# A change to a kernel

A Trainium2 kernel in Tile. Each change is traced through the code before it is run; then its result is given, and at the end why.

## The inputs

From the reference program:

~~~python
D_MODEL = 2048
BATCH = 1
SEQ = 256
DEPTH = 1
HEAD_DIM = 64
Q_CHUNK = 128
A_CONFIGS = ((128, 1), (512, 4), (2048, 16))
N_A_GROUPS = len(A_CONFIGS)
A_HEADS_PER_GROUP = 4
A_HEADS = N_A_GROUPS * A_HEADS_PER_GROUP
A_BLOCK = 128
B_HEADS = 8
MOBA_BLOCK = 256
MOBA_TOPK = 3
C_KV_HEADS = 3
C_GROUP = 4
C_HEADS = C_KV_HEADS * C_GROUP
CMP_STRIDE = 16
CMP_LEN = 2 * CMP_STRIDE
CMP_HIDDEN = 128
SLC_BLOCK = 64
SLC_TOPN = 16
WIN = 512
FORCE_SCORE = 1e9
N_HEADS = A_HEADS + B_HEADS + C_HEADS
MIX_WIDTH = N_HEADS * HEAD_DIM
A_WIDTH = 3 * A_HEADS * HEAD_DIM
B_WIDTH = 3 * B_HEADS * HEAD_DIM
C_Q_WIDTH = C_HEADS * HEAD_DIM
C_KV_WIDTH = 6 * C_KV_HEADS * HEAD_DIM
C_GATE_WIDTH = 3 * C_HEADS
IN_WIDTH = A_WIDTH + B_WIDTH + C_Q_WIDTH + C_KV_WIDTH + C_GATE_WIDTH
D_FF = 5632
CONV_WIDTH = 3
N_BUCKETS = 32
T5_MAX_DIST = 2048
EPS = 1e-6
NEG = -1e30
Q_SCALE = HEAD_DIM ** -0.5
kernel_name = "hybrid_dilated_moba_nsa_convffn"
_drawn_inputs = setup_inputs
def setup_inputs(seed: int = 0) -> dict:
    key = jax.random.key(seed)
    ks = jax.random.split(key, 14)
    nrm = jax.random.normal
    f32 = jnp.float32
    return {
        "x": nrm(ks[0], (BATCH, SEQ, D_MODEL), f32),
        "rel_table": 0.5 * nrm(ks[1], (N_HEADS, N_BUCKETS), f32),
        "w_in": nrm(ks[2], (DEPTH, D_MODEL, IN_WIDTH), f32) * D_MODEL ** -0.5,
        "w_out": nrm(ks[3], (DEPTH, MIX_WIDTH, D_MODEL), f32) * MIX_WIDTH ** -0.5,
        "cmp_w1": nrm(ks[4], (DEPTH, 2, CMP_LEN * HEAD_DIM, CMP_HIDDEN), f32) * (CMP_LEN * HEAD_DIM) ** -0.5,
        "cmp_w2": nrm(ks[5], (DEPTH, 2, CMP_HIDDEN, HEAD_DIM), f32) * CMP_HIDDEN ** -0.5,
        "cmp_pe": 0.5 * nrm(ks[6], (DEPTH, 2, CMP_LEN, HEAD_DIM), f32),
        "norm_attn": 1.0 + 0.05 * nrm(ks[7], (DEPTH, D_MODEL), f32),
        "norm_mlp": 1.0 + 0.05 * nrm(ks[8], (DEPTH, D_MODEL), f32),
        "w_up": nrm(ks[9], (DEPTH, D_MODEL, 2 * D_FF), f32) * D_MODEL ** -0.5,
        "conv_w": nrm(ks[10], (DEPTH, CONV_WIDTH, 2 * D_FF), f32) * CONV_WIDTH ** -0.5,
        "conv_b": 0.02 * nrm(ks[11], (DEPTH, 2 * D_FF), f32),
        "w_down": nrm(ks[12], (DEPTH, D_FF, D_MODEL), f32) * D_FF ** -0.5,
        "norm_final": 1.0 + 0.05 * nrm(ks[13], (D_MODEL,), f32),
    }
def setup_inputs(seed=0):
    import zlib
    import numpy as np
    out = dict(_drawn_inputs(seed))
    spreads = {}
    factors = {'norm_attn': 3.355, 'conv_b': 3.863, 'norm_mlp': 3.653}
    for name, (base, spread) in spreads.items():
        noise = np.random.default_rng([zlib.crc32(name.encode()), seed]).standard_normal(out[name].shape)
        drawn = base * np.exp(spread * noise) if base else spread * noise
        out[name] = __import__('jax').numpy.asarray(drawn.astype(out[name].dtype))
    for name, factor in factors.items():
        out[name] = (out[name] * factor).astype(out[name].dtype)
    return out
~~~

## The kernel

This version passes the check below. Parts that the changes do not touch are left out, as marked.

~~~python
import math
from contextlib import ExitStack
import numpy as np
import concourse.bass as bass
import concourse.tile as tile
from concourse import mybir
from concourse.masks import make_identity
from concourse._compat import with_exitstack
F32 = mybir.dt.float32
F32R = mybir.dt.float32r
AF = mybir.ActivationFunctionType
ALU = mybir.AluOpType
AX = mybir.AxisListType
P = 128
S = 256
D = 2048
NK = D // P
HD = 64
DFF = 5632
NF = DFF // P
EPS = 1e-6
BIG = 1e30
NB = 32
MAXD = 2048
NCMP = 15
NH = 2 * 17 + NCMP
CHUNK = 1024
RAW_BUFS, SPLIT_BUFS = 4, 5
NO = 14
TAIL = D - NO * P
KEPT = NK * 2 * S // TAIL
FULL_BUFS, KEY_BUFS, QUERY_BUFS, PTS_BUFS = 1, 9, 12, 6
GA = 768
OFF_B = 2304
OFF_C = 3840
OFF_KV = OFF_C + 768
OFF_G = OFF_KV + 1152
def _cols(start, n=HD):
    return list(range(start, start + n))
def _kv(i, kv):
    return _cols(OFF_KV + i * 192 + kv * HD)
def _plan():
    fm, names = [], {}
    def add(name, cols):
        assert len(cols) == P
        names[name] = len(fm)
        fm.append(cols)
    kvs = [(0, 0), (0, 1), (0, 2), (1, 0), (1, 1), (1, 2), (2, 0), (2, 1), (2, 2), (4, 0), (4, 1), (4, 2)]
    for u in range(6):
        add(f"ckv{u}", _kv(*kvs[2 * u]) + _kv(*kvs[2 * u + 1]))
    for p in range(6):
        add(f"cq{p}", _cols(OFF_C + p * P, P))
    for sp in range(2):
        for g in range(3):
            for j, c in enumerate("qk"):
                add(f"a{c}{g}{sp}", _cols(g * GA + j * 256 + sp * P, P))
    for p in range(4):
        for j, c in enumerate("qk"):
            add(f"b{c}{p}", _cols(OFF_B + j * 512 + p * P, P))
    tm = {
        "c": sum((_kv(3, kv) for kv in range(3)), []) + sum((_kv(5, kv) for kv in range(3)), []) + _cols(OFF_G, 36),
        "a0": sum((_cols(g * GA + 512, P) for g in range(3)), []),
        "a1": sum((_cols(g * GA + 512 + P, P) for g in range(3)), []),
        "b": _cols(OFF_B + 1024, 512),
    }
    return fm, names, tm
_FM, _NAMES, _TM = _plan()
_TMOFF = {}
_o = 0
for _k, _v in _TM.items():
    _TMOFF[_k] = _o
    _o += NK * len(_v)
_TMLEN = _o
@with_exitstack
def trunk(ctx, tc, xT, wfm, wtm, wout, wup, wdown, wlast, gT, w1, w2, pe, relT, convp, onehot, maskc, cmask, vbmask, out, out_t):
    nc = tc.nc
    V, A, T, G, DMA = nc.vector, nc.scalar, nc.tensor, nc.gpsimd, nc.sync.dma_start
    cp = ctx.enter_context(tc.tile_pool(name="const", bufs=1))
    wp = ctx.enter_context(tc.tile_pool(name="w", bufs=SPLIT_BUFS))
    mm = ctx.enter_context(tc.tile_pool(name="mm", bufs=3, space=bass.MemoryType.PSUM))
    dr = ctx.enter_context(tc.tile_pool(name="dr", bufs=1, space=bass.MemoryType.DRAM))
    ones = cp.tile([P, P], F32, name="ones")
    V.memset(ones, 1.0)
    ident = cp.tile([P, P], F32, name="ident")
    make_identity(nc, ident)
    GX = 3 * NK
    gx = cp.tile([P, GX + NK * S], F32, name="gx")
    gv = gx[:, :GX].rearrange("p (a k) -> p a k", a=3)
    x = gx[:, GX:].rearrange("p (k s) -> p k s", k=NK)
    warm = cp.tile([P, 1], F32, name="warm")
    def warm_sqrt(src):
        A.activation(warm, src, AF.Sqrt)
    warm_sqrt(ones[:, :1])
    idle = mm.tile([P, 512], F32, name="mm")
    for _ in range(6):
        T.matmul(idle[:, :P], ones, ones, start=True, stop=True)
    def split_w(src, n, before=None, raw=None, load=DMA):
        if before:
            before()
        raw = wp.tile([P, CHUNK], F32, name="raw", bufs=RAW_BUFS) if raw is None else raw()
        if src is not None:
            dst = raw[:, :n]
            load(dst if len(src.shape) == 2 else dst.rearrange("p (u c) -> p u c", u=src.shape[1]), src)
        wh = wp.tile([P, CHUNK], F32R, name="wh")
        A.copy(wh[:, :n], raw[:, :n])
        wl = wp.tile([P, CHUNK], F32R, name="wl")
        V.tensor_tensor(wl[:, :n], raw[:, :n], wh[:, :n].bitcast(F32), ALU.subtract)
        return wh, wl
    class Weights:
        def __init__(self, jobs, lead):
            self.jobs, self.at, self.lead, self.ready = jobs, 0, lead, []
        def get(self):
            while self.at < len(self.jobs) and len(self.ready) < self.lead:
                self.ready.append(split_w(*self.jobs[self.at]))
                self.at += 1
            return self.ready.pop(0)
    class Rms:
        def __init__(self, sums):
            self.ps = ps = mm.tile([P, 512], F32, name="mm")
            for tt in range(2):
                for i, q in enumerate(sums):
                    T.matmul(ps[:, tt:tt + 1], q[:, tt * P:(tt + 1) * P], ones[:, :1], start=i == 0, stop=i == len(sums) - 1)
            var = cp.tile([P, 2], F32, name="var")
            V.tensor_scalar(var, ps[:, :2], 1.0 / D, EPS, ALU.mult, ALU.add)
            r = self.r = cp.tile([P, 2], F32, name="rtok")
            A.activation(r, var, AF.Sqrt)
            V.reciprocal(r, r)
            t = cp.tile([P, 2], F32, name="rtmp")
            V.scalar_tensor_tensor(t, var, -0.5, r, ALU.mult, ALU.mult)
            V.tensor_mul(t, t, r)
            V.scalar_tensor_tensor(r, t, 1.5, r, ALU.add, ALU.mult)
        def spread(self, keep=True):
            ps = self.ps
            for tt in range(2):
                T.matmul(ps[:, S + tt * P:S + (tt + 1) * P], self.r[:, tt:tt + 1].to_broadcast([P, P]), ident, start=True, stop=True)
            if not keep:
                return ps[:, S:]
            rb = cp.tile([P, S], F32, name="rbc")
            V.tensor_copy(rb, ps[:, S:])
            return rb
    def split_x(gi, kts, xx):
        for kt in kts:
            A.activation(xx[:, kt, 0, :], x[:, kt, :], AF.Copy, scale=gv[:, gi, kt:kt + 1])
            V.scalar_tensor_tensor(xx[:, kt, 1, :], x[:, kt, :], gv[:, gi, kt:kt + 1], xx[:, kt, 0, :].bitcast(F32), ALU.mult, ALU.subtract)
    xx = cp.tile([P, NK, 2, S], F32R, name="xx")
    def product(ps, a, b, m, start, stop):
        def high():
            T.matmul(ps, a, m.rearrange("p c s -> p (c s)"), start=start, stop=stop)
        if start:
            high()
        T.matmul(ps[:, :S], b, m[:, 0, :], start=False, stop=False)
        if not start:
            high()
    def product_in_one(ps, a, b, m, start, stop):
        T.matmul(ps[:, :S], a, m[:, 0, :], start=start, stop=False)
        T.matmul(ps[:, :S], a, m[:, 1, :], start=False, stop=False)
        T.matmul(ps[:, :S], b, m[:, 0, :], start=False, stop=stop)
    def products(ps, w, n, kt0, m, start, stop, one=product):
        wh, wl = w
        for i in range(n):
            one(ps, wh[:, i * P:(i + 1) * P], wl[:, i * P:(i + 1) * P], m[:, kt0 + i], start and i == 0, stop and i == n - 1)
    def gather(pool, ps, bufs):
        t = pool.tile([P, S], F32, name="low", bufs=bufs)
        A.copy(t, ps[:, S:])
        V.tensor_tensor(t, ps[:, :S], t, ALU.add)
        return t
    with tc.tile_pool(name="sc", bufs=2, space=bass.MemoryType.PSUM) as scp, \
            tc.tile_pool(name="pt", bufs=2, space=bass.MemoryType.PSUM) as ptp, \
            tc.tile_pool(name="op", bufs=1, space=bass.MemoryType.PSUM) as opp, \
            tc.tile_pool(name="at", bufs=1) as ap, tc.tile_pool(name="rot", bufs=2) as rp:
        jobs = []
        def fm_jobs(name):
            u = _NAMES[name]
            for c in range(2):
                jobs.append((wfm[u, :, c * CHUNK:(c + 1) * CHUNK], CHUNK))
        def tm_jobs(name):
            n = 2 * len(_TM[name])
            for c in range(8):
                o = _TMOFF[name] + c * n
                jobs.append((wtm[:, o:o + n], n))
        order = [("t", "c")] + [("f", f"cq{p}") for p in range(6)]
        for sp in range(2):
            order += [("f", f"a{c}{g}{sp}") for g in range(3) for c in "qk"] + [("t", f"a{sp}")]
        order += [("f", f"b{c}{p}") for p in range(4) for c in "qk"]
        order.insert(len(order) - 8, ("t", "b"))
        ssq = cp.tile([P, S], F32, name="ssq2")
        acc = ap.tile([P, 4, S], F32, name="acc", tag="vb")
        def squares(a, b):
            if b <= 4:
                A.activation(acc[:, a:b, :], x[:, a:b, :], AF.Square)
                return
            for o in range(a, b, 2):
                sq = rp.tile([P, 2, S], F32, name="k", bufs=KEY_BUFS)
                A.activation(sq, x[:, o:o + 2, :], AF.Square)
                part = acc[:, o % 4:o % 4 + 2, :]
                V.tensor_tensor(part, part, sq, ALU.add)
        def x_load(*cuts):
            def go():
                for a, b in zip(cuts, cuts[1:]):
                    i, j = GX * (a > 0) + a * S, GX + b * S
                    DMA(gx[:, i:j], xT[:, i:j])
                    split_x(0, range(a, b), xx)
            return go
        blocks = [(0, 3, 0, 1, (0, 1)), (3, 3, 0, 1, None), (0, 3, 1, 1, (1, 2)), (3, 3, 1, 1, None), (0, 4, 2, 2, (2, 4)), (4, 2, 2, 2, None)]
        for g in range(1, 4):
            cuts = (4 * g, 4 * g + 4) if g == 1 else (4 * g, 4 * g + 2, 4 * g + 4)
            blocks += [(0, 2, 4 * g, 4, cuts), (2, 2, 4 * g, 4, None), (4, 2, 4 * g, 4, None)]
        for u, nu, kt, nk, cuts in blocks:
            src = wfm[u:u + nu, :, kt * P:(kt + nk) * P].rearrange("u p c -> p u c")
            jobs.append((src[:, 0, :] if nu == 1 else src, nu * nk * P, x_load(*cuts) if cuts else None)
                        + ((lambda: rp.tile([P, 384], F32, name="p", bufs=6), A.dma_start if (u, kt) == (0, 0) else DMA) if kt < 2 else ()))
        for kind, name in order:
            (fm_jobs if kind == "f" else tm_jobs)(name)
        for o in range(NK):
            jobs.append((wout[0, o, :, :768], 768))
            jobs.append((wout[0, o, :, 768:1536], 768))
        for o in range(0, NK, 2):
            jobs.append((wout[1, o // 2, :, :1024], 1024))
        wq = Weights(jobs, 3)
        st = {}
        def norm(n):
            st["rbc"] = n.spread()
            rt = st["rt"] = ap.tile([P, 2, 2], F32, name="rt2")
            V.tensor_copy(rt[:, :, 0], n.r)
            V.tensor_scalar_mul(rt[:, :, 1], n.r, -1.0)
        flip = ap.tile([P, P], F32, name="flip")
        relt = ap.tile([NB, NB], F32, name="relt")
        G.dma_start(relt, relT)
        oneh = rp.tile([NB, 384], F32, name="sb")
        G.dma_start(oneh, onehot)
        mc = rp.tile([NB, 384], F32, name="p", bufs=6)
        G.dma_start(mc, maskc)
        cm = ap.tile([P, 2, 2, 16], F32, name="cm")
        G.dma_start(cm, cmask)
        vbm = ap.tile([P, 4, 2], F32, name="vbm")
        G.dma_start(vbm, vbmask)
        pet = ap.tile([P, 2, 16], F32, name="pet")
        G.dma_start(pet, pe)
        w2t = ap.tile([P, 2, P], F32, name="w2t", tag="ob")
        G.dma_start(w2t, w2)
        table = dr.tile([NB, 384], F32, name="table")
        def biases():
            V.tensor_copy(flip, ident[:, ::-1])
            ps = opp.tile([P, 512], F32, name="o")
            T.matmul(ps[:NB, :384], relt, oneh, start=True, stop=True)
            rs = rp.tile([NB, 384], F32, name="p", bufs=6)
            V.scalar_tensor_tensor(rs, ps[:NB, :384], -1.0, mc, ALU.mult, ALU.add)
            G.dma_start(table, rs)
        def bias_tile(h):
            t = rp.tile([P, 2 * P], F32, name="bias", bufs=3)
            row = table[h:h + 1, 0:256]
            G.dma_start(t, bass.AP(tensor=row.tensor, offset=row.offset, ap=[[1, P], [1, 256]]))
            return t
        def half(i):
            return slice(64 * i, 64 * i + 64)
        def turned(t):
            return t.rearrange("p (b c) -> p b c", c=P)[:, :, ::-1]
        K2 = [ap.tile([P, 3, 272], F32, name=f"k2_{i}", tag=f"va{i}") for i in range(2)]
        qs, ks = {}, {}
        vt = {}
        def evac(name, ps):
            rbc = st["rbc"]
            full = gather(rp, ps, FULL_BUFS)
            if name[:3] == "ckv" and int(name[3]) < 3:
                u = int(name[3])
                for hf in range(2):
# ... lines 267 to 273 left out
            if name[1] == "q":
                for hf in range(2):
                    a, b = half(hf), half(1 - hf)
                    q = qs[name, hf] = rp.tile([P, S], F32R, name="q", bufs=QUERY_BUFS)
# ... lines 278 to 280 left out
                    V.scalar_tensor_tensor(to[1], src, -(HD ** -0.5), to[0].bitcast(F32), ALU.mult, ALU.subtract)
                return
            for hf in range(2):
                key = ("c",) + divmod(2 * (int(name[3]) - 3) + hf, 3) if name[0] == "c" else (name, hf)
                a, b = half(hf), half(1 - hf)
                k = ks[key] = rp.tile([P, 2, S], F32R, name="k", bufs=KEY_BUFS)
                A.copy(k[a, 0, :], full[a, :])
                A.copy(k[b, 0, :], full[a, :])
                V.tensor_tensor(k[a, 1, :], full[a, :], k[a, 0, :].bitcast(F32), ALU.subtract)
                A.copy(k[b, 1, :], k[a, 1, :].bitcast(F32))
        def clear():
            for t in K2:
                G.memset(t, 0.0)
        def fm_unit(name):
            ps = mm.tile([P, 512], F32, name="mm")
            for c in range(2):
                products(ps, wq.get(), 8, 8 * c, xx, c == 0, c == 1)
                yield
            evac(name, ps)
        def first_units():
            pss = [pool.tile([P, 512], F32, name=n) for pool, n in
                   ((mm, "mm"), (opp, "o"), (scp, "sc"), (scp, "sc"), (mm, "mm"), (ptp, "pt"))]
            for u, nu, kt, nk, _ in blocks:
                if (u, kt) == (0, 12):
                    clear()
                    squares(8, 12)
                    squares(12, 16)
                    V.tensor_tensor(acc[:, :2, :], acc[:, :2, :], acc[:, 2:, :], ALU.add)
                    V.tensor_tensor(ssq, acc[:, 0, :], acc[:, 1, :], ALU.add)
                    n = Rms([ssq])
                if u == 0 and kt in (4, 8):
                    for o in range(kt - 4, kt, 2):
                        squares(o, o + 2)
                w = wq.get()
                if u == 4 and kt > 2:
                    i = kt // 4 - 1
                    for j in ((0,), (1,), (2, 3))[i]:
                        DMA(w1t[:, j, :], w1[j // 2, :, j % 2 * 1024:j % 2 * 1024 + 1024])
                for j in range(nu):
                    products(pss[u + j], tuple(t[:, nk * P * j:nk * P * (j + 1)] for t in w), nk, kt, xx, kt == 0, kt == 12)
                    if kt == 12:
                        if u + j == 0:
                            norm(n)
                        evac(f"ckv{u + j}", pss[u + j])
        def tm_group(name):
            n = len(_TM[name])
            pss = [mm.tile([P, 512], F32, name="mm") for _ in range(2)]
            for c in range(8):
                wh, wl = wq.get()
                for i in range(2):
                    kt = 2 * c + i
                    a, b = wh[:, i * n:(i + 1) * n], wl[:, i * n:(i + 1) * n]
                    for tt in range(2):
                        ts = slice(tt * P, tt * P + P)
                        T.matmul(pss[tt][:, :n], xx[:, kt, 0, ts], a, start=kt == 0, stop=False)
                        T.matmul(pss[tt][:, :n], xx[:, kt, 1, ts], a, start=False, stop=False)
                        T.matmul(pss[tt][:, :n], xx[:, kt, 0, ts], b, start=False, stop=kt == NK - 1)
                yield
            nv = n - n % P
            v = vt[name] = ap.tile([P, 2, nv], F32, name=f"v_{name}", tag=f"v{name}")
            rt = st["rt"]
            if name == "c":
                ge = st["gate"] = ap.tile([P, 2, 36], F32, name="gate")
# ... lines 344 to 353 left out
        def compress():
            ups = ptp.tile([P, 512], F32, name="pt")
            for i in range(2):
                k2 = K2[i][:, :, 16:256].rearrange("p h (b l) -> p h b l", l=16)
                V.tensor_tensor(k2, k2, pet[:, i, :].unsqueeze(1).unsqueeze(1).to_broadcast([P, 3, 15, 16]), ALU.add)
            for l in range(16):
                for i in range(2):
                    T.matmul(ups[i * 64:i * 64 + NH, :P], K2[i].rearrange("p h c -> p (h c)")[:, 16 + l:16 + l + 16 * NH - 15:16],
                             w1t[:, 2 * i + l // 8, l % 8 * P:(l % 8 + 1) * P], start=l == 0, stop=l == 15)
            hs = rp.tile([P, P], F32, name="bias", bufs=3)
            G.memset(hs, 0.0)
            for i in range(2):
                A.copy(hs[i * 64:i * 64 + NH, :], ups[i * 64:i * 64 + NH, :P])
            yield
            hps = ptp.tile([P, 512], F32, name="pt")
            T.transpose(hps[:, :P], hs, ident)
            oo.append(ap.tile([P, 12, 2, S], F32R, name="oo", tag="oo"))
            hT = ap.tile([P, 2, 51], F32, name="hT")
            V.memset(hT, 0.0)
            hid = hT[:, :, :NH]
            A.copy(hid, hps[:, :P].rearrange("p (i n) -> p i n", i=2)[:, :, :NH])
            t = rp.tile([P, 2, NH], F32, name="p", bufs=6)
            V.tensor_mul(t, hid, hid)
            V.tensor_scalar(t, t, 0.044715, 1.0, ALU.mult, ALU.add)
            V.tensor_mul(t, t, hid)
            th = rp.tile([P, 2, NH], F32, name="pts", bufs=PTS_BUFS)
            A.activation(th, t, AF.Tanh, scale=math.sqrt(2.0 / math.pi))
            V.tensor_scalar(th, th, 0.5, 0.5, ALU.mult, ALU.add)
            V.tensor_mul(hid, th, hid)
            yield
            hr = ap.tile([P, 12, 16], F32, name="hr")
            V.memset(hr, 0.0)
            for h in range(3):
                V.tensor_copy(hr[:, 4 * h:4 * h + 4, :NCMP], hT[:, 1, 17 * h:17 * h + NCMP].unsqueeze(1).to_broadcast([P, 4, NCMP]))
            yield
            ps = ptp.tile([P, 512], F32, name="pt")
            T.matmul(ps[:, :51], w2t[:, 0, :], hT[:, 0, :], start=True, stop=True)
            T.matmul(ps[:, 128:256], hr[:, :8, :].rearrange("p h n -> p (h n)"), w2t[:, 1, :], start=True, stop=True)
            T.matmul(ps[:64, 256:384], hr[:, 8:, :].rearrange("p h n -> p (h n)"), w2t[:, 1, :], start=True, stop=True)
            kc = cmp["k"] = ap.tile([P, 3, 32], F32R, name="kc")
            src = ps[:, :51].rearrange("p (h n) -> p h n", n=17)[:, :, :16]
            A.copy(kc[:, :, :16], src)
            V.tensor_tensor(kc[:, :, 16:], src, kc[:, :, :16].bitcast(F32), ALU.subtract)
            big = cmp["big"] = ap.tile([P, 8, P], F32, name="cvals", tag="vb")
            vb = cmp["vb"] = [big[:, :4, :], big[:64, 4:6, :]]
            for j, (r, n) in enumerate(((P, 4), (64, 2))):
                src = ps[:r, 128 + 128 * j:256 + 128 * j].rearrange("p (c e) -> p c e", c=2)
                for p in range(n):
                    V.tensor_tensor(vb[j][:, p, :].rearrange("p (c e) -> p c e", c=2), src,
                                    vbm[:r, p, :].unsqueeze(2).to_broadcast([r, 2, HD]), ALU.mult)
            yield
        def cmp_attention():
            ge = st["gate"].rearrange("p t g -> p (t g)")
            ps = ptp.tile([P, 512], F32, name="pt")
            T.matmul(ps[:, :72], flip, ge, start=True, stop=True)
            V.tensor_copy(ge, ps[:, :72])
            sm = rp.tile([P, 2, 12, 16], F32, name="sb")
            for tt in range(2):
                sps = scp.tile([P, 512], F32, name="sc")
# ... lines 413 to 418 left out
            mn = ap.tile([P, 24], F32, name="cmn")
            V.tensor_reduce(mn, sm2, AX.X, ALU.min)
            V.tensor_tensor(sm2, sm2, mn.unsqueeze(2).to_broadcast([P, 24, 16]), ALU.subtract)
            e = rp.tile([P, 2, 12, 16], F32, name="p", bufs=6)
# ... lines 423 to 427 left out
            den = ap.tile([P, 24], F32, name="cden")
# ... lines 429 to 435 left out
            tp = ptp.tile([P, 512], F32, name="pt")
# ... lines 437 to 439 left out
            pc = cmp["pc"] = [cmp["big"][:, 6:8, :].rearrange("p a b -> p (a b)"), ap.tile([64, S], F32, name="pc1")]
# ... lines 441 to 444 left out
            def __init__(self, q, key, v, col, h, group, hf):
                self.q, self.key, self.v, self.col, self.h, self.group, self.hf = q, key, v, col, h, group, hf
        def scores(n):
            n.bias = st[n.h]
            n.s = scp.tile([P, 512], F32, name="sc")
            q = qs[n.q, n.hf]
            k = ks[n.key]
            T.matmul(n.s[:, :S], q[:, :P], k[:, :, :P], start=True, stop=True)
            for c in range(2):
                T.matmul(n.s[:, S:], q[:, P:], k[:, c, :], start=c == 0, stop=c == 1)
        def ahead(insts, j):
            for i in insts[j:j + 3]:
                if i.h not in st:
                    st[i.h] = bias_tile(i.h)
        def softmax(n):
            sb = rp.tile([P, 384], F32, name="sb")
            n.nm = rp.tile([P, 2], F32, name="nm", bufs=8)
            n.den = rp.tile([P, 2], F32, name="den", bufs=8)
            n.p = rp.tile([P, 384], F32, name="p", bufs=6)
# ... lines 464 to 467 left out
            if n.group != "a":
                n.f = rp.tile([P, 2], F32, name="f", bufs=8)
# ... lines 470 to 475 left out
        def mix(three):
            m = rp.tile([P, 2], F32, name="mixm")
            V.tensor_tensor(m, three[0].nm, three[1].nm, ALU.min)
            V.tensor_tensor(m, m, three[2].nm, ALU.min)
            w = rp.tile([P, 3, 2], F32, name="mixw")
# ... lines 481 to 483 left out
            s = rp.tile([P, 3, 2], F32, name="mixs")
            for g, n in enumerate(three):
                V.scalar_tensor_tensor(s[:, g, :], n.den, 1e-30, w[:, g, :], ALU.max, ALU.mult)
            t = rp.tile([P, 2], F32, name="mixt")
# ... lines 488 to 490 left out
            for g, n in enumerate(three):
                n.f = rp.tile([P, 2], F32, name="f", bufs=8)
                V.tensor_tensor(n.f, t, w[:, g, :], ALU.mult)
        def scale(n):
            V.tensor_scalar_mul(n.p[:, :P], n.p[:, :P], n.f[:, 0:1])
            V.tensor_scalar_mul(n.p[:, P:], n.p[:, P:], n.f[:, 1:2])
        def turn(n):
            n.t = ptp.tile([P, 512], F32, name="pt")
            T.transpose(n.t[:, :P], n.p[:, :P], ident)
            T.transpose(n.t[:, P:S], n.p[:, P:S], ident)
            T.transpose(n.t[:, S:384], n.p[:, S:384], ident)
            n.ts = rp.tile([P, 384], F32, name="pts", bufs=PTS_BUFS)
            A.copy(n.ts.rearrange("p (b c) -> p b c", c=P), turned(n.t[:, :384]))
        def values(heads):
            o = opp.tile([P, 512], F32, name="o")
            one = heads[0].group in "sw"
            if one:
                p = (heads[0].h - 20) // 2
                T.matmul(o[:, :S], cmp["vb"][p // 4][:, p % 4, :], cmp["pc"][p // 4], start=True, stop=False)
            lo, hi = slice(0, P), slice(P, S)
            for i in range(len(heads) - 2, -1, -2):
                if one:
                    at, parts = 0, ((1, hi, slice(S, 384), False, False), (0, slice(0, S), slice(0, S), False, i == 0))
                else:
                    at, parts = i // 2 * S, ((0, hi, hi, True, False), (1, hi, slice(S, 384), False, True), (0, lo, lo, True, True))
                for kt, cols, src, start, stop in parts:
                    for n in (heads[i + 1], heads[i]):
                        T.matmul(o[half(n.hf), at + cols.start:at + cols.stop], vt[n.v][:, kt, n.col:n.col + HD], n.ts[:, src], start=start, stop=stop)
            for i in range(0, len(heads), 2):
                if not one or i:
                    keep(heads[i].done, o[:, 0 if one else i // 2 * S:][:, :S])
        def keep(tile_i, o):
            if 6 <= tile_i < 10:
                t = ap.tile([P, 2, S], F32R, name=f"ob{tile_i}", tag=("vc", "va0", "va1", "ob")[tile_i - 6])
            else:
                t = oo[0][:, tile_i if tile_i < 6 else tile_i - 4]
            oparts[tile_i] = t
            A.copy(t[:, 0, :], o)
            V.tensor_tensor(t[:, 1, :], o, t[:, 0, :].bitcast(F32), ALU.subtract)
# ... lines 530 to 543 left out
        def c_attention():
            insts = []
            for p in range(6):
                kv = p // 2
                for br, (grp, base) in enumerate((("s", 0), ("w", 192))):
                    for hf in range(2):
                        i = Inst(f"cq{p}", ("c", br, kv), "c", base + kv * HD, 20 + 2 * p + hf, grp, hf)
                        i.done = 10 + p if grp == "w" else None
                        insts.append(i)
            yield from cmp_attention()
            yield from pipeline(insts, 2, lambda j: scale(insts[j]))
# ... lines 555 to 561 left out
            def after(j):
                if j >= 4:
                    three = insts[j - 4::2]
                    mix(three)
                    for i in three:
                        scale(i)
            yield from pipeline(insts, 6, after)
        def b_attention():
            insts = []
            for p in range(4):
                for hf in range(2):
                    i = Inst(f"bq{p}", (f"bk{p}", hf), "b", (2 * p + hf) * HD, 12 + 2 * p + hf, "b", hf)
                    i.done = 6 + p
                    insts.append(i)
            yield from pipeline(insts, 2, lambda j: scale(insts[j]))
        side = []
        def step():
            while side:
                try:
                    next(side[0])
                    return
                except StopIteration:
                    side.pop(0)
        def drain():
            while side:
                step()
        w1t = ap.tile([P, 4, 8 * P], F32, name="w1t", tag="oo")
        with tc.manual_schedule(engines={mybir.EngineType.SP}):
            first_units()
        biases()
        side.append(compress())
        ticks = 0
        for kind, name in order:
            unit = fm_unit(name) if kind == "f" else tm_group(name)
            for k, _ in enumerate(unit):
                if kind == "f" or k % 2 == 1:
                    ticks += 1
# ... lines 599 to 601 left out
            if name == "cq5":
                drain()
                side.append(c_attention())
            if name in ("a0", "a1"):
                side.append(a_attention(int(name[1])))
            if name == "bk3":
                side.append(b_attention())
        def add_to_x(o, ps, halves=2):
            for c in range(halves):
                V.tensor_tensor(x[:, o, :], ps[:, c * S:(c + 1) * S], x[:, o, :], ALU.add)
        first = [10, 11, 12, 13, 14, 15, 0, 1, 2, 3, 4, 5]
        for o in range(NK):
            ps = mm.tile([P, 512], F32, name="mm")
# ... lines 615 to 621 left out
        ssq2 = cp.tile([P, S], F32, name="ssq2")
        xx = cp.tile([P, NK, 2, S], F32R, name="xx")
        for o in range(NK):
            if o % 2 == 0:
                w = wq.get()
            ps = mm.tile([P, 512], F32, name="mm")
# ... lines 628 to 632 left out
            if o % 2 == 1:
                sq = rp.tile([P, 2, S], F32, name="k", bufs=KEY_BUFS)
# ... lines 635 to 640 left out
    jobs = []
# ... lines 642 to 648 left out
    kept = cp.tile([P, KEPT * TAIL], F32, name="xx")
    per = CHUNK // TAIL
    for c in [*range(0, NF, per), *range(0, KEPT, per)]:
        at = slice(c * TAIL, (c + per) * TAIL)
        jobs.append((None, CHUNK, None, lambda at=at: kept[:, at]) if c < KEPT else (wlast[:, at], CHUNK))
    wq = Weights(jobs, 3)
    with tc.tile_pool(name="act", bufs=1) as fp, tc.tile_pool(name="frot", bufs=2) as rp, \
            tc.tile_pool(name="up", bufs=5, space=bass.MemoryType.PSUM) as fps:
        cw = fp.tile([P, 2 * NF, 4], F32, name="cw")
        DMA(cw, convp)
        aa = fp.tile([P, NF, 2, S], F32R, name="aa")
        us = [fp.tile([P, 2 + S], F32, name=f"u{i}") for i in range(3)]
# ... lines 661 to 664 left out
        def conv(n, ps):
            u = us[n % 3]
            V.tensor_mul(u[:, 2:], gather(rp, ps, 1), rbc)
            acc = rp.tile([P, S], F32, name="acc", bufs=3)
# ... lines 669 to 680 left out
        for n in range(2 * NF):
            ps = fps.tile([P, 512], F32, name="up")
# ... lines 683 to 693 left out
        ssq3 = cp.tile([P, S], F32, name="ssq2")
        xt = [fp.tile([P, TAIL], F32, name=f"xt{h}", tag=f"u{h}") for h in range(2)]
        gt = fp.tile([P, TAIL], F32, name="gt", tag="u2")
        for o in range(NO):
            if o == 1:
                G.dma_start(gt, gT)
                ps = fps.tile([P, 512], F32, name="up")
# ... lines 701 to 707 left out
            ps = fps.tile([P, 512], F32, name="up")
# ... lines 709 to 712 left out
            sq = rp.tile([P, S], F32, name="sq", bufs=1)
# ... lines 714 to 720 left out
        part = fp.tile([P, 2], F32, name="part")
        chunks = list(range(0, NF, per))
        split = {}
        def finish(h, y):
            ts = slice(h * P, h * P + P)
            if h == 0:
                sums = mm.tile([P, 512], F32, name="mm")
# ... lines 728 to 731 left out
            sq = rp.tile([P, TAIL], F32, name="sq", bufs=1)
            var, r, t = (fp.tile([P, 1], F32, name=f"{n}{h}") for n in ("var", "r", "t"))
# ... lines 734 to 740 left out
            rb = mm.tile([P, 512], F32, name="mm")[:, :P]
# ... lines 742 to 745 left out
            for o, cuts in ((0, (0, 2, 5, 8)), (8, (8, 11, NO))):
                w = wp.tile([P, CHUNK], F32, name="raw", bufs=RAW_BUFS).rearrange("p (k s) -> p k s", s=P)
# ... lines 748 to 752 left out
        for h in range(2):
            ts = slice(h * P, h * P + P)
            ps = fps.tile([P, 512], F32, name="up")
# ... lines 756 to 771 left out
        for _ in ending:
            pass
def _buckets():
    n = np.arange(256)
    nf = np.maximum(n, 1).astype(np.float32)
    me = NB // 2
    large = me + (np.log(nf / np.float32(me)) / np.float32(math.log(MAXD / me)) * np.float32(NB - me)).astype(np.int32)
    return np.where(n < me, n, np.minimum(large, NB - 1))
def _constants():
    dist = 255 - np.arange(384)
    bucket = _buckets()[np.clip(dist, 0, 255)]
    onehot = (bucket[None, :] == np.arange(NB)[:, None]).astype(np.float32)
# ... lines 784 to 787 left out
    maskc = np.where(ok, 0.0, BIG).astype(np.float32)
    t = np.arange(256)
    n = np.arange(16)
    vis = (n[None, :] < NCMP) & (16 * n[None, :] + 31 <= t[:, None])
    cm = np.stack([np.where(vis, 0.0, BIG), np.where(vis, 1.0, 0.0)]).astype(np.float32)
    cm = np.ascontiguousarray(cm.reshape(2, 2, P, 16)[:, :, ::-1].transpose(2, 0, 1, 3))
    r = np.arange(P)[:, None, None]
    vbm = ((r // 32 == np.arange(4)[None, :, None]) & ((r % 32) // 16 == np.arange(2)[None, None, :])).astype(np.float32)
    return onehot, maskc, cm, vbm
def _tiles(w):
    k, n = w.shape
    return np.ascontiguousarray(w.reshape(k // P, P, n // P, P).transpose(2, 1, 0, 3).reshape(n // P, P, k))
def kernel(x, rel_table, w_in, w_out, cmp_w1, cmp_w2, cmp_pe, norm_attn, norm_mlp, w_up, conv_w, conv_b, w_down, norm_final):
    import concourse.bacc as _bacc
    from concourse.bass_utils import run_bass_kernel_spmd as _run
    x, rel_table, w_in, w_out, cmp_w1, cmp_w2, cmp_pe, norm_attn, norm_mlp, w_up, conv_w, conv_b, w_down, norm_final = (
        np.asarray(a) for a in (x, rel_table, w_in, w_out, cmp_w1, cmp_w2, cmp_pe, norm_attn, norm_mlp, w_up, conv_w, conv_b, w_down, norm_final))
    def feat(v):
        return np.moveaxis(v.reshape(v.shape[:-1] + (v.shape[-1] // P, P)), -1, 0)
    asc = np.ascontiguousarray
    wi = w_in[0].reshape(NK, P, -1)
    fm = np.concatenate([wi[:, :, c].transpose(1, 0, 2).reshape(1, P, D) for c in _FM])
    tm = np.concatenate([wi[:, :, c].transpose(1, 0, 2).reshape(P, -1) for c in _TM.values()], axis=1)
    wo = _tiles(w_out[0]).reshape(NK, P, NK, P)
    first = [10, 11, 12, 13, 14, 15, 0, 1, 2, 3, 4, 5]
    wo1 = asc(wo[:, :, first, :]).reshape(NK, P, 12 * P)
    wo2 = asc(wo[:, :, 6:10, :].reshape(NK // 2, 2, P, 4 * P).transpose(0, 2, 1, 3)).reshape(NK // 2, P, 8 * P)
    wu = _tiles(w_up[0])
    wu = asc(wu.reshape(2, NF, P, D).transpose(1, 0, 2, 3).reshape(2 * NF, P, D))
    cw = np.concatenate([conv_w[0], conv_b], axis=0)
    cw = feat(cw).reshape(P, 4, 2, NF).transpose(0, 3, 2, 1).reshape(P, 2 * NF, 4)
    w1 = cmp_w1[0].reshape(2, 2, 16, HD, P).transpose(0, 1, 3, 2, 4).reshape(2, P, 16 * P)
    pe = cmp_pe[0].reshape(2, 2, 16, HD).transpose(1, 3, 0, 2).reshape(P, 2, 16)
    w2 = np.concatenate([cmp_w2[0], cmp_w2[0]], axis=2).transpose(1, 0, 2)
    onehot, maskc, cm, vbm = _constants()
    ins = {
        "xT": np.concatenate([feat(np.stack([norm_attn[0], norm_mlp[0], norm_final])).reshape(P, 3 * NK),
                              feat(x[0]).transpose(0, 2, 1).reshape(P, NK * S)], axis=1),
        "wfm": fm, "wtm": tm, "wo1": wo1, "wo2": wo2, "wup": wu, "wdown": _tiles(w_down[0][:, :NO * P]),
        "wlast": w_down[0][:, NO * P:].reshape(NF, P, TAIL).transpose(1, 0, 2).reshape(P, NF * TAIL),
        "gT": np.repeat(norm_final[None, NO * P:], P, axis=0),
        "w1": w1, "w2": w2, "pe": pe, "relT": rel_table.T,
        "convp": cw, "onehot": onehot, "maskc": maskc, "cmask": cm, "vbmask": vbm,
    }
    nc = _bacc.Bacc("TRN2", target_bir_lowering=False, num_devices=1)
    arrays, args = {}, []
    for name, a in ins.items():
        a = asc(a)
        arrays[f"in_{name}_dram"] = a
        args.append(nc.dram_tensor(f"in_{name}_dram", a.shape, mybir.dt.from_np(a.dtype), kind="ExternalInput").ap())
    out = nc.dram_tensor("out_0_dram", (2, P, NO, P), F32, kind="ExternalOutput").ap()
    out_t = nc.dram_tensor("out_1_dram", (2, P, TAIL), F32, kind="ExternalOutput").ap()
    args[3:5] = [(args[3], args[4])]
    with tile.TileContext(nc, schedule_with_timeline_sim=True) as tc:
        trunk(tc, args[0], args[1], args[2], _Pair(*args[3]), *args[4:], out, out_t)
    r = _run(nc, [arrays], core_ids=[0])
    o, ot = r.results[0]["out_0_dram"], r.results[0]["out_1_dram"]
    return np.concatenate([o.transpose(0, 3, 2, 1).reshape(1, S, NO * P), ot.reshape(1, S, TAIL)], axis=2)
class _Pair:
    def __init__(self, a, b):
        self.p = (a, b)
    def __getitem__(self, i):
        return self.p[i[0]][i[1:]]
~~~

## The check

Each version is built for the chip and then run in the instruction-level simulator with its race detector on. The run must end, and the outputs must be finite and agree with the reference within bounds. A version can fail by a data race, a semaphore race, a deadlock, NaN or inf, wrong values, a read of memory that it has not written, or a refusal by the build. The simulator fills memory that was never written with NaN and refuses most reads of bytes that still belong to an earlier tile. Tile gives a tile its slot at its first write; tiles of one tag take their slots in the order in which the code first writes them, while other ready work may be reordered; a deadlock over slots is found when the kernel is built.

## Change 1, to the kernel above

~~~diff
--- before.py
+++ after.py
@@ -65,6 +65,13 @@
     }
     return fm, names, tm
 _FM, _NAMES, _TM = _plan()
+def _blocks():
+    r = [(0, 2, 0, 1, (0, 1)), (2, 4, 0, 1, None)] + [(0, 6, kt, 1, None) for kt in range(1, 8)]
+    for kt in (8, 12):
+        r += [(0, 2, kt, 4, (kt, kt + 2, kt + 4)), (2, 2, kt, 4, None), (4, 2, kt, 4, None)]
+    return r
+_BLOCKS = _blocks()
+BY_ONE = 9
 _TMOFF = {}
 _o = 0
 for _k, _v in _TM.items():
@@ -72,7 +79,7 @@
     _o += NK * len(_v)
 _TMLEN = _o
 @with_exitstack
-def trunk(ctx, tc, xT, wfm, wtm, wout, wup, wdown, wlast, gT, w1, w2, pe, relT, convp, onehot, maskc, cmask, vbmask, out, out_t):
+def trunk(ctx, tc, xT, wfirst, wfm, wtm, wout, wup, wdown, wlast, gT, w1, w2, pe, relT, convp, onehot, maskc, cmask, vbmask, out, out_t):
     nc = tc.nc
     V, A, T, G, DMA = nc.vector, nc.scalar, nc.tensor, nc.gpsimd, nc.sync.dma_start
     cp = ctx.enter_context(tc.tile_pool(name="const", bufs=1))
@@ -92,15 +99,21 @@
         A.activation(warm, src, AF.Sqrt)
     warm_sqrt(ones[:, :1])
     idle = mm.tile([P, 512], F32, name="mm")
-    for _ in range(6):
-        T.matmul(idle[:, :P], ones, ones, start=True, stop=True)
-    def split_w(src, n, before=None, raw=None, load=DMA):
+    full = cp.tile([P, P], F32R, name="full")
+    V.tensor_copy(full, ones)
+    for _ in range(5):
+        T.matmul(idle.rearrange("p (a c) -> p a c", c=P), full, full.unsqueeze(1).to_broadcast([P, 4, P]), start=True, stop=True)
+    def split_w(src, n, before=None, raw=None, kt=None):
         if before:
             before()
         raw = wp.tile([P, CHUNK], F32, name="raw", bufs=RAW_BUFS) if raw is None else raw()
         if src is not None:
             dst = raw[:, :n]
-            load(dst if len(src.shape) == 2 else dst.rearrange("p (u c) -> p u c", u=src.shape[1]), src)
+            DMA(dst if len(src.shape) == 2 else dst.rearrange("p (u c) -> p u c", u=src.shape[1]), src)
+        if kt is not None:
+            split_x(0, [kt], xx, raw[:, :S].unsqueeze(1))
+            G.tensor_copy(x[:, kt, :], raw[:, :S])
+            raw, n = raw[:, S:], n - S
         wh = wp.tile([P, CHUNK], F32R, name="wh")
         A.copy(wh[:, :n], raw[:, :n])
         wl = wp.tile([P, CHUNK], F32R, name="wl")
@@ -138,10 +151,11 @@
             rb = cp.tile([P, S], F32, name="rbc")
             V.tensor_copy(rb, ps[:, S:])
             return rb
-    def split_x(gi, kts, xx):
-        for kt in kts:
-            A.activation(xx[:, kt, 0, :], x[:, kt, :], AF.Copy, scale=gv[:, gi, kt:kt + 1])
-            V.scalar_tensor_tensor(xx[:, kt, 1, :], x[:, kt, :], gv[:, gi, kt:kt + 1], xx[:, kt, 0, :].bitcast(F32), ALU.mult, ALU.subtract)
+    def split_x(gi, kts, xx, src=None):
+        for i, kt in enumerate(kts):
+            t = x[:, kt, :] if src is None else src[:, i, :]
+            A.activation(xx[:, kt, 0, :], t, AF.Copy, scale=gv[:, gi, kt:kt + 1])
+            V.scalar_tensor_tensor(xx[:, kt, 1, :], t, gv[:, gi, kt:kt + 1], xx[:, kt, 0, :].bitcast(F32), ALU.mult, ALU.subtract)
     xx = cp.tile([P, NK, 2, S], F32R, name="xx")
     def product(ps, a, b, m, start, stop):
         def high():
@@ -170,7 +184,7 @@
             tc.tile_pool(name="at", bufs=1) as ap, tc.tile_pool(name="rot", bufs=2) as rp:
         jobs = []
         def fm_jobs(name):
-            u = _NAMES[name]
+            u = _NAMES[name] - 6
             for c in range(2):
                 jobs.append((wfm[u, :, c * CHUNK:(c + 1) * CHUNK], CHUNK))
         def tm_jobs(name):
@@ -201,14 +215,12 @@
                     DMA(gx[:, i:j], xT[:, i:j])
                     split_x(0, range(a, b), xx)
             return go
-        blocks = [(0, 3, 0, 1, (0, 1)), (3, 3, 0, 1, None), (0, 3, 1, 1, (1, 2)), (3, 3, 1, 1, None), (0, 4, 2, 2, (2, 4)), (4, 2, 2, 2, None)]
-        for g in range(1, 4):
-            cuts = (4 * g, 4 * g + 4) if g == 1 else (4 * g, 4 * g + 2, 4 * g + 4)
-            blocks += [(0, 2, 4 * g, 4, cuts), (2, 2, 4 * g, 4, None), (4, 2, 4 * g, 4, None)]
-        for u, nu, kt, nk, cuts in blocks:
-            src = wfm[u:u + nu, :, kt * P:(kt + nk) * P].rearrange("u p c -> p u c")
-            jobs.append((src[:, 0, :] if nu == 1 else src, nu * nk * P, x_load(*cuts) if cuts else None)
-                        + ((lambda: rp.tile([P, 384], F32, name="p", bufs=6), A.dma_start if (u, kt) == (0, 0) else DMA) if kt < 2 else ()))
+        at = 0
+        for u, nu, kt, nk, cuts in _BLOCKS:
+            n = nu * nk * P + S * (nu == 6)
+            small = (lambda: rp.tile([P, 384], F32, name="p", bufs=6)) if nu * nk < 4 else None
+            jobs.append((wfirst[:, at:at + n], n, x_load(*cuts) if cuts else None, small, kt if nu == 6 else None))
+            at += n
         for kind, name in order:
             (fm_jobs if kind == "f" else tm_jobs)(name)
         for o in range(NK):
@@ -224,23 +236,18 @@
             V.tensor_copy(rt[:, :, 0], n.r)
             V.tensor_scalar_mul(rt[:, :, 1], n.r, -1.0)
         flip = ap.tile([P, P], F32, name="flip")
+        G.memset(flip, 0.0)
+        G.affine_select(out=flip, in_=flip, compare_op=ALU.not_equal, fill=1.0, base=1 - P, pattern=[[1, P]], channel_multiplier=1)
         relt = ap.tile([NB, NB], F32, name="relt")
-        G.dma_start(relt, relT)
         oneh = rp.tile([NB, 384], F32, name="sb")
-        G.dma_start(oneh, onehot)
         mc = rp.tile([NB, 384], F32, name="p", bufs=6)
-        G.dma_start(mc, maskc)
         cm = ap.tile([P, 2, 2, 16], F32, name="cm")
-        G.dma_start(cm, cmask)
         vbm = ap.tile([P, 4, 2], F32, name="vbm")
-        G.dma_start(vbm, vbmask)
         pet = ap.tile([P, 2, 16], F32, name="pet")
-        G.dma_start(pet, pe)
         w2t = ap.tile([P, 2, P], F32, name="w2t", tag="ob")
-        G.dma_start(w2t, w2)
         table = dr.tile([NB, 384], F32, name="table")
+        constants = {8: ((relt, relT), (oneh, onehot), (mc, maskc), (pet, pe)), 12: ((w2t, w2), (cm, cmask), (vbm, vbmask))}
         def biases():
-            V.tensor_copy(flip, ident[:, ::-1])
             ps = opp.tile([P, 512], F32, name="o")
             T.matmul(ps[:NB, :384], relt, oneh, start=True, stop=True)
             rs = rp.tile([NB, 384], F32, name="p", bufs=6)
@@ -300,24 +307,35 @@
         def first_units():
             pss = [pool.tile([P, 512], F32, name=n) for pool, n in
                    ((mm, "mm"), (opp, "o"), (scp, "sc"), (scp, "sc"), (mm, "mm"), (ptp, "pt"))]
-            for u, nu, kt, nk, _ in blocks:
+            for u, nu, kt, nk, _ in _BLOCKS[:BY_ONE]:
+                wh, wl = wq.get()
+                if kt % 2 == 0 and kt and u == 0:
+                    squares(kt - 2, kt)
+                for j in range(nu):
+                    T.matmul(pss[u + j], wh[:, j * P:(j + 1) * P], xx[:, kt].rearrange("p c s -> p (c s)"), start=kt == 0, stop=False)
+                for j in range(nu):
+                    T.matmul(pss[u + j][:, :S], wl[:, j * P:(j + 1) * P], xx[:, kt, 0, :], start=False, stop=False)
+            st["pss"] = pss
+        def rest_of_first():
+            pss = st["pss"]
+            for u, nu, kt, nk, _ in _BLOCKS[BY_ONE:]:
                 if (u, kt) == (0, 12):
                     clear()
-                    squares(8, 12)
                     squares(12, 16)
                     V.tensor_tensor(acc[:, :2, :], acc[:, :2, :], acc[:, 2:, :], ALU.add)
                     V.tensor_tensor(ssq, acc[:, 0, :], acc[:, 1, :], ALU.add)
                     n = Rms([ssq])
-                if u == 0 and kt in (4, 8):
-                    for o in range(kt - 4, kt, 2):
-                        squares(o, o + 2)
                 w = wq.get()
-                if u == 4 and kt > 2:
-                    i = kt // 4 - 1
-                    for j in ((0,), (1,), (2, 3))[i]:
+                if kt == 8:
+                    squares(6 + u, 8 + u)
+                if u == 2 and kt in constants:
+                    for c in constants[kt]:
+                        DMA(*c)
+                if u == 4:
+                    for j in ((0, 1), (2, 3))[kt // 4 - 2]:
                         DMA(w1t[:, j, :], w1[j // 2, :, j % 2 * 1024:j % 2 * 1024 + 1024])
                 for j in range(nu):
-                    products(pss[u + j], tuple(t[:, nk * P * j:nk * P * (j + 1)] for t in w), nk, kt, xx, kt == 0, kt == 12)
+                    products(pss[u + j], tuple(t[:, nk * P * j:nk * P * (j + 1)] for t in w), nk, kt, xx, False, kt == 12)
                     if kt == 12:
                         if u + j == 0:
                             norm(n)
@@ -369,7 +387,7 @@
             T.transpose(hps[:, :P], hs, ident)
             oo.append(ap.tile([P, 12, 2, S], F32R, name="oo", tag="oo"))
             hT = ap.tile([P, 2, 51], F32, name="hT")
-            V.memset(hT, 0.0)
+            G.memset(hT, 0.0)
             hid = hT[:, :, :NH]
             A.copy(hid, hps[:, :P].rearrange("p (i n) -> p i n", i=2)[:, :, :NH])
             t = rp.tile([P, 2, NH], F32, name="p", bufs=6)
@@ -382,7 +400,7 @@
             V.tensor_mul(hid, th, hid)
             yield
             hr = ap.tile([P, 12, 16], F32, name="hr")
-            V.memset(hr, 0.0)
+            G.memset(hr, 0.0)
             for h in range(3):
                 V.tensor_copy(hr[:, 4 * h:4 * h + 4, :NCMP], hT[:, 1, 17 * h:17 * h + NCMP].unsqueeze(1).to_broadcast([P, 4, NCMP]))
             yield
@@ -586,8 +604,11 @@
             while side:
                 step()
         w1t = ap.tile([P, 4, 8 * P], F32, name="w1t", tag="oo")
-        with tc.manual_schedule(engines={mybir.EngineType.SP}):
+        E = mybir.EngineType
+        with tc.manual_schedule(engines={E.SP, E.Activation, E.DVE, E.PE}):
             first_units()
+        with tc.manual_schedule(engines={E.SP}):
+            rest_of_first()
         biases()
         side.append(compress())
         ticks = 0
@@ -807,10 +828,16 @@
     asc = np.ascontiguousarray
     wi = w_in[0].reshape(NK, P, -1)
     fm = np.concatenate([wi[:, :, c].transpose(1, 0, 2).reshape(1, P, D) for c in _FM])
+    first = []
+    for u, nu, kt, nk, _ in _BLOCKS:
+        if nu == 6:
+            first.append(x[0, :, kt * P:(kt + 1) * P].T)
+        first.append(fm[u:u + nu, :, kt * P:(kt + nk) * P].transpose(1, 0, 2).reshape(P, -1))
+    first = np.concatenate(first, axis=1)
+    fm = fm[6:]
     tm = np.concatenate([wi[:, :, c].transpose(1, 0, 2).reshape(P, -1) for c in _TM.values()], axis=1)
     wo = _tiles(w_out[0]).reshape(NK, P, NK, P)
-    first = [10, 11, 12, 13, 14, 15, 0, 1, 2, 3, 4, 5]
-    wo1 = asc(wo[:, :, first, :]).reshape(NK, P, 12 * P)
+    wo1 = asc(wo[:, :, [10, 11, 12, 13, 14, 15, 0, 1, 2, 3, 4, 5], :]).reshape(NK, P, 12 * P)
     wo2 = asc(wo[:, :, 6:10, :].reshape(NK // 2, 2, P, 4 * P).transpose(0, 2, 1, 3)).reshape(NK // 2, P, 8 * P)
     wu = _tiles(w_up[0])
     wu = asc(wu.reshape(2, NF, P, D).transpose(1, 0, 2, 3).reshape(2 * NF, P, D))
@@ -823,7 +850,7 @@
     ins = {
         "xT": np.concatenate([feat(np.stack([norm_attn[0], norm_mlp[0], norm_final])).reshape(P, 3 * NK),
                               feat(x[0]).transpose(0, 2, 1).reshape(P, NK * S)], axis=1),
-        "wfm": fm, "wtm": tm, "wo1": wo1, "wo2": wo2, "wup": wu, "wdown": _tiles(w_down[0][:, :NO * P]),
+        "wfirst": first, "wfm": fm, "wtm": tm, "wo1": wo1, "wo2": wo2, "wup": wu, "wdown": _tiles(w_down[0][:, :NO * P]),
         "wlast": w_down[0][:, NO * P:].reshape(NF, P, TAIL).transpose(1, 0, 2).reshape(P, NF * TAIL),
         "gT": np.repeat(norm_final[None, NO * P:], P, axis=0),
         "w1": w1, "w2": w2, "pe": pe, "relT": rel_table.T,
@@ -837,9 +864,9 @@
         args.append(nc.dram_tensor(f"in_{name}_dram", a.shape, mybir.dt.from_np(a.dtype), kind="ExternalInput").ap())
     out = nc.dram_tensor("out_0_dram", (2, P, NO, P), F32, kind="ExternalOutput").ap()
     out_t = nc.dram_tensor("out_1_dram", (2, P, TAIL), F32, kind="ExternalOutput").ap()
-    args[3:5] = [(args[3], args[4])]
+    args[4:6] = [_Pair(args[4], args[5])]
     with tile.TileContext(nc, schedule_with_timeline_sim=True) as tc:
-        trunk(tc, args[0], args[1], args[2], _Pair(*args[3]), *args[4:], out, out_t)
+        trunk(tc, *args, out, out_t)
     r = _run(nc, [arrays], core_ids=[0])
     o, ot = r.results[0]["out_0_dram"], r.results[0]["out_1_dram"]
     return np.concatenate([o.transpose(0, 3, 2, 1).reshape(1, S, NO * P), ot.reshape(1, S, TAIL)], axis=2)
~~~

### Trace

1. The diff, hunk by hunk.
   - `_BLOCKS` and `BY_ONE = 9` replace the local `blocks`.
   - `trunk` takes a new argument `wfirst`.
   - The warm-up uses a new F32R tile `full` (pool `const`, 512 bytes) and writes all of `idle`'s bank.
   - `split_w` loses `load` and gains `kt`. It then splits x from `raw[:, :S]` and copies it to `x` on GpSimd.
   - `split_x` gains `src`.
   - `fm_jobs` uses `_NAMES[name] - 6`. The jobs of the first units read `wfirst`.
   - `flip` comes from `affine_select`. The constants move from early GpSimd DMAs to SP DMAs at kt 8 and 12.
   - `first_units` is cut in two, with SP, Activation, DVE and PE in manual order for the first part.
   - `hT` and `hr` are cleared on GpSimd.
   - The host packs `first`, drops six units of `fm`, and shifts the pair of arguments.

2. Block list and widths. Entries 0 and 1 are `(0,2,0,1)` and `(2,4,0,1)`. Entries 2 to 8 are `(0,6,kt,1)` for kt 1..7, and entries 9 to 14 are three each for kt 8 and 12. So `_BLOCKS[:9]` ends exactly at kt 7.
   - Entry 0 has n = 256 and takes a `p` tile of 384.
   - Entry 1 has n = 512, in `raw`.
   - Entries 2 to 8 have n = 768 + 256 = 1024 = `CHUNK`.
   - Entries 9 to 14 have n = 2*4*128 = 1024.
   
   No access exceeds its tile. After `raw, n = raw[:, S:], n - S` the copies cover 768 columns, all written by the DMA.

3. Does the host layout agree? For `nu == 6` the host appends `x[0, :, kt*P:(kt+1)*P].T`, shape [128, 256]. Then come the units through `.transpose(1, 0, 2).reshape(P, -1)`, unit-major with nk*128 columns each. The device reads x from `raw[:, :S]` and unit j at `wh[:, j*P:(j+1)*P]` or `nk * P * j`. Entry (p, s) of the x part is x[s, kt*128+p], the same as `feat(x[0]).transpose(0, 2, 1)`. The offset `at` advances by the same widths that the host concatenates. `fm = fm[6:]` comes after packing. The first six names are `ckv0..5`, and `order` holds none of them, so the smallest index is `cq0`: 6 - 6 = 0.

4. Arguments. `ins` begins xT, wfirst, wfm, wtm, wo1, wo2, so `args[4:6] = [_Pair(...)]` becomes `wout`. The rest match the signature through `vbmask`, then `out, out_t`. The host's reused name `first` now holds the packed array until `ins` reads it, since the literal list is written inline in the `wo1` line and no longer takes the name.

5. Who writes x and gv? Entry 0 runs `x_load(0, 1)`: i = 0, j = 48 + 256, so gv and x[:, 0] arrive. Entries 2..8 write x[:, 1..7] by `G.tensor_copy(x[:, kt, :], raw[:, :S])`, SBUF to SBUF in F32, legal for GpSimd. Entries 9 and 12 load 8..12 and 12..16: i = 48 + 8*256 for kt 8. `split_x` with `src` reads `src[:, 0, :]`, shape [P, S], scaled by `gv[:, 0, kt:kt+1]`. All 16 x columns and all 16 `xx` columns are written once.

6. Are the squares traced after those writes, each once? The lead is 3, so get number k (from 0) traces jobs through k+2.
   - At entry 3 (kt 2) `squares(0, 2)` follows the x copy of entry 2, traced at get 0.
   - kt 4 gives (2,4) and kt 6 gives (4,6).
   - Then (6,8), (8,10) and (10,12) run at entries 9, 10, 11. Load 8..12 was traced at get 7.
   - `squares(12, 16)` is traced before get 12. Job 12's load was traced at get 10.
   
   acc[:, 0:2] and acc[:, 2:4] are plainly written by (0,2) and (2,4). Later pairs add at `o % 4` equal to 0 or 2. The sum covers 0..15 exactly.

7. PSUM groups. At kt 0, unit u+j gets `start=kt == 0` on the full 512-column high product, then the low one with start False. Each unit sits in its own bank. `(2,4,0,1)` starts units 2..5, and entry 0 starts units 0 and 1. kt 1..7 and kt 8 only add. kt 12 closes on `high()` with stop at i = 3. The Trainium skill's PSUM page says a first matmul clears the bits of the whole bank in the quadrants it writes. No second start falls on an open group, so partial sums survive. Banks: mm 3 + sc 2 + pt 2 + op 1 = 8. The tiles are idle and two of `pss` in mm, then `o`, two `sc`, one `pt`. `Rms` takes idle's slot after the warm-up.

8. The warm-up. `full` is written by `V.tensor_copy(full, ones)` before PE reads it. The moving pattern is [128, 4, 128] = 512 columns and the output is 512 fp32, one bank. Both operands are F32R, and `idle` is never read. Nothing depends on its value.

9. Can manual order on four engines close a cycle over slots? Tile `wh` of job j+5 waits for job j. It is traced at get j+3, after the matmuls of entry j. `raw` has 4 slots: entry 1 is the first `raw`, and its fourth successor (job 5) waits for the copy, subtract and GpSimd reads of job 1. The ACT and DVE reads were traced earlier. The GpSimd copy depends only on its own DMA and slot. ACT's `squares(0, 2)` waits for GpSimd's copy of x[:, 1], whose inputs come from an SP DMA traced well before. Every wait points backward in the traced order, including across to `rest_of_first`, where PE is free again.

10. GpSimd neighbours: `memset` of `flip`, then `affine_select` in place, then the copies. The skill's GPSIMD page warns that consecutive Pool instructions are no barrier between cores. Here each partition is rewritten by its own core, and the framework also tracks the dependency. Value: 1 - 128 + p + i = 0 at i = 127 - p gets fill 1.0 and elsewhere the zero stays. The removed `ident[:, ::-1]` has its one where 127 - i = p, the same place.

11. Late constants. relt, oneh, mc and pet are first written at entry 10, and w2t, cm, vbm at entry 13. `biases()` and `compress()` are traced after `rest_of_first()`. `mc` shares tag `p` (6 slots) with job 0's tile, which frees after its split. `oneh` is the first `sb`. `w2t` precedes any `ob9`. w1t: kt 8 loads slices 0 and 1, kt 12 loads 2 and 3, all four before `compress`. `hT` and `hr` in SBUF may be cleared by GpSimd, and the later ACT and DVE writes overlap them in tracked tiles.

12. Space in the first phase, in bytes per partition.
    - const: 3*512 + 16576 + 32 + 32768 + 1024 + 96 + 1024 = 53056.
    - w: 16384 + 2*20480 = 57344.
    - at: vb 4096, flip 512, relt 128, cm 256, vbm 32, pet 128, ob 2048, va 6528, vc 3072, rt2 32, gate 288, oo 24576, hT 416, hr 768, kc 384, cmn and cden 192, pc1 1024 = 44480.
    - rot: k 18432, p 9216, sb 3072, low 1024, bias 3072, q 12288, pts 9216, small ones 1024 = 57344.
    
    The sum is 212224 against 208 KiB = 212992, so 768 are left with `full` counted. The omitted lines may hold small tiles.

13. Space in the second phase: 53056 + 57344 + aa 90112 + cw 1408 + u 3168 + low 1024 + acc 3072 + sq 1024 + small about 224 = 210432, leaving 2560. `conv` and the lines around it are partly left out, so an unseen tile could use that margin. What is printed fits in both phases.

14. Weighing. No printed line gives a wrong index, an unwritten read or a cycle. The riskiest new access is the GpSimd fill of x[:, 1..7] read by `squares` and later by the residual. It closes on `G.tensor_copy(x[:, kt, :], raw[:, :S])`, traced before each reader. The remaining doubt is the 512 bytes of `full` against a thin SBUF margin, a build refusal if unseen tiles fill it. The forecast is a pass.

Verdict before the run: it passes the check (chance of passing: 82 in 100).

### Result

The version passed the check. It also gave the right result on a Trainium2 chip.

## Why change 1 passed

A near version read memory that it had not written, or went out of bounds:

~~~text
RuntimeError: Attempt to read data for sbuf tensor xx_84 (id: 11) accessed memory that's uninitialized
~~~

From that version to this one:

~~~diff
--- before.py
+++ after.py
@@ -111,4 +111,8 @@
             dst = raw[:, :n]
             DMA(dst if len(src.shape) == 2 else dst.rearrange("p (u c) -> p u c", u=src.shape[1]), src)
+        if kt is not None:
+            split_x(0, [kt], xx, raw[:, :S].unsqueeze(1))
+            G.tensor_copy(x[:, kt, :], raw[:, :S])
+            raw, n = raw[:, S:], n - S
         wh = wp.tile([P, CHUNK], F32R, name="wh")
         A.copy(wh[:, :n], raw[:, :n])
~~~

The risk is that blocks with `nu == 6` pass no `cuts`, so `x_load` never runs for kt 1 to 7. Their x arrives in the first 256 columns of the 1024-column `raw` tile. `split_x(0, [kt], xx, raw[:, :S].unsqueeze(1))` is then the only writer of both halves of `xx[:, kt]` for those kt.

The near version lacks exactly that block. Its message names `xx_84` as uninitialized. The message does not name the reader; likely it is the kt 1 matmul in `first_units`, whose moving operand is `xx[:, kt].rearrange("p c s -> p (c s)")`. kt 0 was filled by `x_load(0, 1)`.

The same block does two more jobs. `G.tensor_copy(x[:, kt, :], raw[:, :S])` fills `x` before `squares` and the residual read it. `raw, n = raw[:, S:], n - S` drops the x columns, so `wh[:, j * P:(j + 1) * P]` holds unit j. Without that shift, units 0 and 1 would multiply by x columns (not run).

The deciding rule comes from the check and the message: bytes must be written before they are read. Order holds because `wq.get()` traces job k+2 by get k, so the split of job 2 is traced at get 0, before the matmuls of entry 2.

The trace in hindsight. The forecast was right. Step 5 decided it: it follows `split_x` with `src` and counts all 16 `xx` columns written, the property that the near version breaks. Step 2 adds the 768 remaining columns and step 6 the order of tracing. The last step names the GpSimd fill of `x` as riskiest; the near run stopped on `xx`, written by the line above in the same block. One clause of step 9 is false: it lists GpSimd reads of job 1, but job 1 is `(2, 4, 0, 1, None)`, which gets `kt=None`, so only the ACT copy and the DVE subtract read its `raw`. The first `raw` slot that also waits for a GpSimd read is the one job 6 takes from job 2. The conclusion of step 9 stands, because that read too is traced earlier. 

Steps 12 and 13 form totals of 212224 and 210432 bytes while some lines are left out. The build settles the open doubt: everything fits with `full` included. The build also settles the possible slot cycle of step 9.

To carry over. When a change carries an input inside another operand's load and skips the old loader for some blocks, check for each such block that every derived tile (here `xx` and `x`) still has a writer traced before its first reader, and that the remaining columns are re-based.
